# A change to a kernel

A Trainium2 kernel in raw Bass. Each change is traced through the code before it is run; then its result is given, and at the end why.

## The inputs

From the reference program:

~~~python
D_MODEL = 1024
BATCH = 1
SEQ = 256
DEPTH = 2
N_EVEN = (DEPTH + 1) // 2
N_ODD = DEPTH // 2
DIFF_HEADS = 4
DIFF_QK_DIM = 64
DIFF_V_DIM = 2 * DIFF_QK_DIM
ATTN_Q_BLOCK = 128
MOBA_HEADS = 4
MOBA_HEAD_DIM = 128
MOBA_BLOCK = 256
MOBA_TOPK = 3
MOBA_Q_CHUNK = 64
DIFF_QK_W = DIFF_HEADS * 2 * DIFF_QK_DIM
DIFF_V_W = DIFF_HEADS * DIFF_V_DIM
MOBA_W = MOBA_HEADS * MOBA_HEAD_DIM
HY_IN_W = 2 * DIFF_QK_W + DIFF_V_W + 3 * MOBA_W
HY_MIX_W = DIFF_V_W + MOBA_W
GLA_HEADS = 4
GLA_K_W = D_MODEL // 2
GLA_V_W = D_MODEL
GLA_DK = GLA_K_W // GLA_HEADS
GLA_DV = GLA_V_W // GLA_HEADS
GLA_GATE_RANK = 16
GLA_GATE_NORM = 16.0
GLA_CHUNK = 64
GLA_IN_W = 2 * GLA_K_W + 2 * GLA_V_W + GLA_GATE_RANK
D_FF = 4 * D_MODEL
ROPE_THETA = 10000.0
LN_EPS = 1e-5
RMS_EPS = 1e-5
DEEPNORM_ALPHA = (2 * DEPTH) ** 0.25
DEEPNORM_BETA = (8 * DEPTH) ** -0.25
N_MIXERS = 2
N_ATTN_LAYERS = (DEPTH + 1) // 2
N_POOL_LAYERS = DEPTH // 2
GRID_W = 64
EPS = 1e-6
HEAD_DIM = 64
N_KV_HEADS = 4
def setup_inputs(seed=0):
    out = dict(first_inputs(seed))
    for name, value in second_inputs(seed + 1).items():
        if name != "x":
            out[name + "_2"] = value
    return out
def setup_inputs(seed=0):
    import zlib
    import numpy as np
    out = dict(_drawn_inputs(seed))
    spreads = {}
    factors = {'diff_subln': 8.0,
     'gla_b_gate': 8.0,
     'gla_norm': 8.0,
     'attn_norm_2': 3.687,
     'attn_q_gain_2': 8.0,
     'attn_k_gain_2': 7.687,
     'xattn_norm_2': 7.551,
     'mem_norm_2': 5.282,
     'ffn_conv_b_2': 2.941}
    for name, (base, spread) in spreads.items():
        noise = np.random.default_rng([zlib.crc32(name.encode()), seed]).standard_normal(out[name].shape)
        drawn = base * np.exp(spread * noise) if base else spread * noise
        out[name] = jnp.asarray(drawn.astype(out[name].dtype))
    for name, factor in factors.items():
        out[name] = (out[name] * factor).astype(out[name].dtype)
    return out
~~~

## The kernel

This version passes the check below. Parts that the changes do not touch are left out, as marked.

~~~python
from contextlib import ExitStack
import numpy as np
import concourse.bass as bass
from concourse import mybir
from concourse.alu_op_type import AluOpType as ALU
ACT = mybir.ActivationFunctionType
AX = mybir.AxisListType.X
F32 = mybir.dt.float32
F32R = mybir.dt.float32r
BF16 = mybir.dt.bfloat16
U8 = mybir.dt.uint8
P = 128
D = 1024
T = 256
TT = T // P
KT = D // P
# ... lines 17 to 21 left out
EPS_RMS1 = 1e-5
EPS_RMS2 = 1e-6
LAMBDA_INIT = 0.2
# ... lines 25 to 30 left out
CH = 512
# ... lines 32 to 45 left out
A_NAT = 0
# ... lines 47 to 51 left out
XA_P, XA_PT, XA_K, XA_V = 0, 1024, 5632, 7680
# ... lines 53 to 57 left out
class Stage:
    slabs = frees = readies = 0
    def __init__(self, n, evacs, readies=0, prep=4):
        self.s0, self.f0, self.r0 = Stage.slabs, Stage.frees, Stage.readies
        Stage.slabs += n
        Stage.frees += prep + evacs
        Stage.readies += readies
# ... lines 65 to 67 left out
def plan():
    Stage.slabs = Stage.frees = Stage.readies = 0
    st = {}
# ... lines 71 to 85 left out
    st["wo"] = Stage(4, 0, 2)
# ... lines 87 to 93 stand in the diff
            fill("H")
        st[f"conv{i}"] = Stage(3 * CV_GROUPS, 2 * CV_GROUPS)
    for name, stage in st.items():
# ... lines 97 to 110 left out
def x_count(name, t=TT - 1):
    return 2 * XS.index(name) + t + 1
def norm_count(name, t=TT - 1):
    return 2 * NORMS.index(name) + t + 1
def at(i, step, k):
    return k if i is None else i * step + k
def build(nc, d):
    st, S = plan()
    out = d["out"]
    with ExitStack() as ctx:
        def sb(name, shape, dt=F32):
            return ctx.enter_context(nc.sbuf_tensor(name, shape, dt))
        def sem(name):
            return ctx.enter_context(nc.semaphore(name))
# ... lines 125 to 127 left out
        xhl = sb("xhl", [P, KT, 2, T], F32R)
        mT = sb("mT", [P, KT, 2, T], F32R)
        X = sb("X", [P, TT, D])
        xn = sb("xn", [P, TT, D])
        arena = sb("arena", [P, A_ALL])
        hh, hl = [nc.alloc_sbuf_tensor_at(name, [P, 2, 2, T], F32R, offset=nc.sbuf_base - 4 * (A_ALL - col)) for name, col in (("hh", FF_HH), ("hl", FF_HL))]
        qk = sb("qk", [P, 16, T])
# ... lines 135 to 137 left out
        zero_bf = sb("zero_bf", [P, CH], BF16)
        bfc = sb("bfc", [P, 2 * P], BF16)
        lam = sb("lam", [P, 4])
        subln = sb("subln", [P, P])
# ... lines 142 to 145 left out
        var = sb("var", [P, TT, 20])
        rstd = sb("rstd", [P, TT, 20])
        rmem = sb("rmem", [P, TT])
        mhalf = sb("mhalf", [P, 20])
# ... lines 150 to 153 left out
        mx = sb("mx", [P, TT, 24])
        nb = sb("nb", [P, TT, 24])
# ... lines 156 to 162 stand in the diff
        ident = con[:, C_IDENT:C_IDENT + P]
# ... lines 164 to 180 left out
        kv_out = ar(KV_OUT, 2, T)
# ... lines 182 to 188 stand in the diff
        lam_in = ar(HY_PT, 4, 64)
# ... lines 190 to 194 left out
        def bank2(b):
            return ps[b].rearrange("p (a t) -> p a t", t=T)
        def bank4(b):
            return ps[b].rearrange("p (a t) -> p a t", t=P)
# ... lines 199 to 205 stand in the diff
            return v.rearrange("p h (n a s) -> p (h n) a s", a=2, s=s)
        raw_loaded = [sem(f"raw_loaded{i}") for i in range(LOWS)]
        wh_ready = sem("wh_ready")
        wl_ready = sem("wl_ready")
        slab_used = sem("slab_used")
        bank_free = sem("bank_free")
        bank_ready = sem("bank_ready")
        tr_done = sem("tr_done")
        xh_done = sem("xh_done")
# ... lines 215 to 227 left out
        pool_init = sem("pool_init")
# ... lines 229 to 231 left out
        var_ready = sem("var_ready")
        mean_ready = sem("mean_ready")
        rstd_ready = sem("rstd_ready")
        x_ready = sem("x_ready")
        xn_ready = sem("xn_ready")
# ... lines 237 to 244 left out
        scores_ready = sem("scores_ready")
        nb_ready = sem("nb_ready")
        exp_done = sem("exp_done")
        moba_free = sem("moba_free")
        diff_w = sem("diff_w")
        pT_ready = sem("pT_ready")
        pT_copied = sem("pT_copied")
        wT_copied = sem("wT_copied")
        pv_done = sem("pv_done")
# ... lines 254 to 264 left out
        gla_small = sem("gla_small")
        z_ready = sem("z_ready")
# ... lines 267 to 283 left out
        mem_lo = sem("mem_lo")
# ... lines 285 to 290 stand in the diff
        py_ready = sem("py_ready")
# ... lines 292 to 294 left out
        HY_PAIRS = []
        for t in range(TT):
            HY_PAIRS += [("diff", t, h) for h in range(4)] + [("moba", t, j) for j in range(2)]
        QK_PAIRS = [("gqa", t, j) for t in range(TT) for j in range(4)]
        XA_PAIRS = [("x", t, j) for j in range(2) for t in range(TT)]
        Q_HY, Q_QK = 0, len(HY_PAIRS)
        Q_XA = [Q_QK + len(QK_PAIRS), Q_QK + len(QK_PAIRS) + len(XA_PAIRS)]
        SCALE = {"diff": 64 ** -0.5, "moba": 128 ** -0.5, "gqa": 64 ** -0.5, "x": 256 ** -0.5}
# ... lines 303 to 310 left out
        def ring(kind):
            return 2 if kind in ("x", "gqa") else 3
        def heads(kind):
            return 4 if kind == "gqa" else 2
        def score_bank(kind, slot, w):
            if kind == "gqa":
                return pall[:, 2 * slot:2 * slot + 2, :].rearrange("p u (j s) -> p j u s", s=T)
            return bank2(slot)[:, :, 0:w]
# ... lines 319 to 355 left out
        def _(pool):
# ... lines 357 to 363 left out
            def step(ins):
                order[0] += 1
                ins.then_inc(pool_order, 1)
                pool.wait_ge(pool_order, order[0])
            def norm(name, nh, scale, eps, ln=False, col=0):
                for t in range(TT):
                    pool.wait_ge(var_ready, norm_count(name, t))
                    dst = rmem[:, t:t + 1] if name == "mem" else rstd[:, t, col:col + nh]
                    src = mv[:, t, 1:2] if ln else var[:, t, col:col + nh]
                    step(nc.gpsimd.tensor_scalar(dst, src, scale, eps, ALU.mult, ALU.add))
                    nc.gpsimd.tensor_tensor(dst, dst, mhalf[:, 0:nh], ALU.pow).then_inc(rstd_ready, 1)
            def load_mem(l):
# ... lines 376 to 382 stand in the diff
                ins.then_inc(kz_ready, 1)
# ... lines 384 to 391 left out
            for l in range(2):
                for a in range(4):
                    src = d["ffn_conv_w"][l, a] if a < 3 else d["ffn_conv_b"][l]
                    nc.gpsimd.dma_start(cw_rows[:, l, a, :], src.rearrange("(j f) -> j f", f=P)).then_inc(cw_loaded, 16)
# ... lines 396 to 412 stand in the diff
            gain("ln_mix_g1", "ln_mix_b1")
# ... lines 414 to 462 left out
        def _(act):
            order = [0]
            def step(ins):
                order[0] += 1
                ins.then_inc(act_order, 1)
                act.wait_ge(act_order, order[0])
# ... lines 469 to 475 left out
            def prep(name, base=0, ts=range(TT)):
                for t in ts:
                    for half in range(2):
# ... lines 479 to 490 stand in the diff
            def copy_b(stage, j, dst, scale=1.0, base=0):
                act.wait_ge(slab_used, stage.s0 + j + 1)
                nc.scalar.activation(dst, bank2(base + j % 4), ACT.Copy, scale=scale).then_inc(bank_free, 1)
            def splits(stage, a, b):
                for j in range(a, b):
                    split(stage.s0 + j + LOOKAHEAD)
            def rms_stats(src, w, v, ts=range(TT), junk=xn):
                for t in ts:
                    act.wait_ge(w, v(t))
                    nc.scalar.activation(junk[:, t, :], src[:, t, :], ACT.Square, accum_out=var[:, t, 0:1]).then_inc(var_ready, 1)
# ... lines 501 to 521 left out
            def x_at(name):
                return lambda t: x_count(name, t)
# ... lines 524 to 536 left out
            def softmax(pairs, q0, beside=None, before=None):
# ... lines 538 to 546 left out
                for q, (kind, t, j) in enumerate(pairs, q0):
# ... lines 548 to 551 left out
                    if q >= 2:
                        act.wait_ge(pT_ready, q - 1)
                    for u in range(heads(kind)):
# ... lines 555 to 561 stand in the diff
                        before(q - q0)
# ... lines 563 to 643 left out
            nc.scalar.dma_start(con[:, C_ROPE_D:C_ALL], d["c_table"][:, C_ROPE_D:C_ALL]).then_inc(rope_loaded, 16)
# ... lines 645 to 651 stand in the diff
# ... lines 652 to 662 left out
            def diff_squares(t):
# ... lines 664 to 672 stand in the diff
# ... lines 673 to 680 left out
# ... lines 681 to 687 stand in the diff
            qk_copy(0)
            for t in range(TT):
                act.wait_ge(z_ready, t + 1)
# ... lines 691 to 738 left out
            def splits_stats(stage, x):
                rms_stats(X, x_ready, x_at(x), (0,))
                splits(stage, 1, 3)
                rms_stats(X, x_ready, x_at(x), (1,))
# ... lines 743 to 749 stand in the diff
            rms_stats(X, x_ready, x_at("ffn1"), (1,))
# ... lines 751 to 782 left out
            for l in range(2):
# ... lines 784 to 805 stand in the diff
                    g = st["kv1"]
# ... lines 807 to 810 left out
                    for b in range(4):
                        act.wait_ge(pmix_ready, b + 1)
# ... lines 813 to 823 stand in the diff
            order = [0]
            def step(ins):
                order[0] += 1
                ins.then_inc(dve_order, 1)
            def sync():
                dve.wait_ge(dve_order, order[0])
# ... lines 830 to 835 left out
            def splits(stage, a, b):
                for j in range(a, b):
                    split(stage.s0 + j + LOOKAHEAD)
# ... lines 839 to 845 left out
            def add_low(k, dst, bank, scale=1.0):
                dve.wait_ge(q_low, k + 1)
                nc.vector.scalar_tensor_tensor(dst, halves(bank)[0], scale, dst, ALU.mult, ALU.add).then_inc(bank_free, 1)
# ... lines 849 to 913 left out
            def wait_a(stage):
                def w(c, t):
                    if t == 0:
                        dve.wait_ge(bank_ready, stage.r0 + c + 1)
                    else:
                        dve.wait_ge(slab_used, stage.s0 + 2 * c + 2)
                return w
# ... lines 921 to 927 left out
            def residual(c, t, wait_ct, base=0):
                cs = slice(c * CH, (c + 1) * CH)
                wait_ct(c, t)
                ins = nc.vector.tensor_tensor(X[:, t, cs], ps[base + 2 * c + t][:, :], X[:, t, cs], ALU.add)
                if c == 1:
                    ins.then_inc(x_ready, 1)
# ... lines 934 to 945 left out
            def rms_apply(name, gain_name, src=X, dst=xn, done=xn_ready, ts=range(TT)):
                gg = gain(gain_name)
                for t in ts:
                    dve.wait_ge(rstd_ready, norm_count(name, t))
                    nc.vector.scalar_tensor_tensor(dst[:, t, :], src[:, t, :], rstd[:, t, 0:1], gg, ALU.mult, ALU.mult).then_inc(done, 1)
# ... lines 951 to 963 left out
            def softmax(pairs, q0, after, first=None):
                def post(q):
                    kind, t, j = pairs[q - q0]
                    w = width(kind, t)
                    if kind == "diff":
# ... lines 969 to 980 stand in the diff
                            dve.wait_ge(pv_done, q - 1)
# ... lines 982 to 985 left out
                        ins.then_inc(pT_copied, 1)
                for q, (kind, t, j) in enumerate(pairs, q0):
# ... lines 988 to 1001 stand in the diff
                    if q > q0:
# ... lines 1003 to 1119 left out
            for k in range(2):
                gk = qkg[:, k, :]
                step(nc.vector.tensor_tensor(ropeg[:, 2 * k, :, :], rope_x[0], gk.unsqueeze(1).to_broadcast([P, TT, 64]), ALU.mult))
                for a in range(2):
# ... lines 1124 to 1126 left out
                    for t in range(TT):
# ... lines 1128 to 1134 stand in the diff
                rope(nat[:, t, 0:1024], xn[:, 0, :], 16, 32, rope_d[0][:, t, :], rope_d[1][:, t, :]).then_inc(rope_done, 1)
# ... lines 1136 to 1145 left out
            blocks(0, HY_FILLS, fs=(1, 3))
# ... lines 1147 to 1155 stand in the diff
                sync()
# ... lines 1157 to 1164 left out
                step(nc.vector.tensor_tensor(dst, bank4(out_bank("diff", t, 0)), rstd[:, t, 0:4].unsqueeze(2).to_broadcast([P, 4, P]), ALU.mult))
                sync()
                nc.vector.tensor_tensor(dst, dst, subln[:, :].unsqueeze(1).to_broadcast([P, 4, P]), ALU.mult).then_inc(xn_ready, 1)
            def beside_hy(k):
# ... lines 1169 to 1171 left out
                    moba_out(0).then_inc(moba_free, 1)
# ... lines 1173 to 1180 stand in the diff
            prep("hy_out", ts=(1,))
# ... lines 1182 to 1196 left out
            for t in range(TT):
                dve.wait_ge(ln_done, t + 1)
                nc.vector.scalar_tensor_tensor(gg[:, t, :], ps[4 + t][:, :], 0.0, gTmp[:, t, :], ALU.min, ALU.subtract).then_inc(g_ready, 1)
            for j in range(1, 4):
                splits(g, 1 + j, 2 + j)
# ... lines 1202 to 1208 stand in the diff
                q2, k2 = two(qk[:, 0:4, :], s), two(qk[:, 4:8, :], s)
# ... lines 1210 to 1337 left out
            prep("wo", ts=(1,))
# ... lines 1339 to 1351 stand in the diff
                    step(nc.vector.reciprocal(rr[:, t, 2 * j:2 * j + 2], rs[:, t, 2 * j:2 * j + 2]))
                    sync()
# ... lines 1354 to 1370 stand in the diff
                conv(f"conv{l}", l, 2 * SQ_GROUPS + CV_GROUPS * l, 2 * CV_GROUPS * l, 2 * SQ_GROUPS + 2 * CV_GROUPS * l)
                w = wait_ffn(st[f"conv{l}"].s0 + 3 * CV_GROUPS, 2 + l)
# ... lines 1373 to 1376 left out
                if l == 0:
# ... lines 1378 to 1381 left out
                    for t in range(TT):
                        for c in range(2):
# ... lines 1384 to 1387 left out
                            ins = nc.vector.tensor_tensor(X[:, t, cs], X[:, t, cs], xn[:, t, cs], ALU.add)
# ... lines 1389 to 1395 stand in the diff
            def slab(s, i=None, step=0):
                pe.wait_ge(wl_ready, at(i, step, s + 1))
# ... lines 1398 to 1410 left out
            def chunk_a(stage, c, j, free=None, base=0, between=None, x=(xh, xl)):
                for half in range(2):
# ... lines 1413 to 1418 left out
                    for t, ks in ((0, (0, 1)), (1, (0, 1)), (0, (2, 3)), (1, (2, 3))) if s < 2 else [(t, range(4)) for t in range(TT)]:
# ... lines 1420 to 1432 left out
                        if half == 1 and t == 0 and 3 in ks:
                            ins.then_inc(bank_ready, 1)
# ... lines 1435 to 1441 stand in the diff
                    ts = slice(t * P, (t + 1) * P)
                    for c in range(2):
# ... lines 1444 to 1450 stand in the diff
                            if c == 0:
                                pe.wait_ge(bank_free, stage.f0 + 2 * t + half + 1)
# ... lines 1453 to 1540 left out
            def open_down(*banks):
                for b in banks:
                    nc.tensor.matmul(ps[b][:, :], zero_bf[:, 0:P], zero_bf[:, :], start=True, stop=False, skip_group_check=True)
# ... lines 1544 to 1563 left out
                def up(g, i=None):
                    if g:
                        pe.wait_ge(bank_free, at(i, TURN // 2, stage.f0 + g + 3))
                    slab_wide(s0 + 2 * g - 1 if g else s0, 2 * (g % 2), i=i, step=TURN, stage=None if g else stage)
# ... lines 1568 to 1597 left out
            def conv(name, base):
                stage = st[name]
                s0 = stage.s0
                def up(g, i=None):
                    s = s0 + 3 * g - 1 if g else s0
                    for a in range(2):
                        pe.wait_ge(bank_free, at(i, 8, stage.f0 + 2 * g + a + 3 if g else stage.f0 + 2 + 2 * a))
                        slab_wide(s + a, 2 * a, i=i, step=12, stage=None if g or a else stage)
# ... lines 1606 to 1615 stand in the diff
                        up(g, i)
# ... lines 1617 to 1667 left out
            def probs_T(q, kind, t, j):
                w = width(kind, t)
                p = ar(pbuf(kind)[0], 2, 2, T)[:, q % 2]
                if kind == "diff":
                    ndiff[0] += 1
# ... lines 1673 to 1680 stand in the diff
                        pe.wait_ge(pT_copied, copied[0] + 1)
                for u in range(1 if kind == "diff" else heads(kind)):
                    for k in range(w // P):
                        c = u * w + k * P
# ... lines 1685 to 1687 left out
            def values(q, kind, t, j, v, mid=None):
# ... lines 1689 to 1691 left out
                pe.wait_ge(wT_copied if kind == "diff" else pT_copied, copied[kind == "diff"])
# ... lines 1693 to 1698 stand in the diff
                    pe.wait_ge(xn_ready, xn_count("qk_heads", 0))
                bank = ps[out_bank(kind, t, j)]
                for u in range(1 if kind == "diff" else heads(kind)):
# ... lines 1702 to 1712 left out
                    for k in range(n):
# ... lines 1714 to 1720 stand in the diff
                for k, pair in enumerate(pairs):
                    a = k + n - 1
                    if a < len(pairs):
# ... lines 1724 to 1731 stand in the diff
                return lambda t: x_count(name, t)
            def xn_at(name):
                return lambda t: xn_count(name, t)
# ... lines 1735 to 1762 left out
# ... lines 1763 to 1770 stand in the diff
# ... lines 1771 to 1774 left out
# ... lines 1775 to 1786 stand in the diff
# ... lines 1787 to 1853 left out
            def first_quad():
# ... lines 1855 to 1857 left out
# ... lines 1858 to 1885 stand in the diff
# ... lines 1886 to 1900 left out
                    for t in range(TT):
                        for gr in range(4):
                            o = ps[2 * t + gr // 2][:, (gr % 2) * T:(gr % 2 + 1) * T]
                            for k in range(2):
                                ins = nc.tensor.matmul(o, mix[:, 2 * gr + k, t * P:(t + 1) * P], ar(PO_W, 8, T)[:, 2 * gr + k, :],
# ... lines 1906 to 1913 stand in the diff
# ... lines 1914 to 2021 left out
        for kind in ("mix", "ffn"):
# ... lines 2023 to 2038 left out
~~~

## The check

Each version is built for the chip and then run in the instruction-level simulator with its race detector on. The run must end, and the outputs must be finite and agree with the reference within bounds. A version can fail by a data race, a semaphore race, a deadlock, NaN or inf, wrong values, a read of memory that it has not written, or a refusal by the build. The simulator fills memory that was never written with NaN and refuses most reads of bytes that still belong to an earlier tile.

## Change 1, to the kernel above

~~~diff
--- before.py
+++ after.py
@@ -87,7 +87,7 @@
     fill("G")
     for i in range(2):
         if i:
-            st["kv1"] = Stage(6, 2 + 4, 2, 0)
+            st["kv1"] = Stage(6, 2 + 2, 2, 0)
         st[f"xq{i}"] = Stage(4, 4)
         st[f"xo{i}"] = Stage(4, 0, 2)
         if i == 0:
@@ -156,7 +156,6 @@
         rs = sb("rs", [P, TT, 24])
         rr = sb("rr", [P, TT, 24])
         qsc = sb("qsc", [P, TT, 2, 16])
-        one_row = sb("one_row", [1, P])
         pall = ctx.enter_context(nc.psum_tensor("ps", [P, 8, CH], F32))
         ps = [pall[:, i, :] for i in range(8)]
         xh, xl = xhl[:, :, 0, :], xhl[:, :, 1, :]
@@ -182,7 +181,6 @@
         at_gain = ar(AT_G, 1, D)[:, 0, :]
         qk_hi = qk[:, 8:16, :].rearrange("p a b -> p (a b)")
         wup = qk_hi[:, 0:512]
-        bgate = qk_hi[0:1, 512:1024]
         hlow = qk_hi[:, 1024:1280]
         kd = xn[:, 0, :].rearrange("p (t n) -> p t n", t=TT)
         maskbf, identbf = bfc[:, 0:P], bfc[:, P:2 * P]
@@ -199,7 +197,7 @@
         def halves(b):
             return [pall[:, b:b + 2, k * T:(k + 1) * T] for k in range(2)]
         def tr_bank(t, half, base=0, pairs=None):
-            return half if pairs == "wo" and t == 0 else base + t + 2 * half
+            return half if pairs in ("wo", "hy_out") and t == 0 else base + t + 2 * half
         def pair(s, n):
             return [v.rearrange("p (k n) -> p k n", n=n) for v in (wh[:, s % RING, :], wl[:, s % LOWS, :])]
         def two(v, s):
@@ -285,6 +283,7 @@
         fill_done = sem("fill_done")
         kv_stored = sem("kv_stored")
         kv_loaded = sem("kv_loaded")
+        last_values = sem("last_values")
         pool_loaded = sem("pool_loaded")
         pmix_ready = sem("pmix_ready")
         pmix_done = sem("pmix_done")
@@ -376,7 +375,6 @@
                 nc.gpsimd.dma_start(mem[l], d["mem"][0].rearrange("(t p) d -> p t d", p=P)).then_inc(mem_loaded, 16)
             nc.gpsimd.memset(mhalf[:, :], -0.5).then_inc(pool_init, 1)
             nc.gpsimd.memset(zero_bf[:, :], 0.0).then_inc(pool_init, 1)
-            nc.gpsimd.memset(one_row[:, :], 1.0).then_inc(pool_init, 1)
             def key_zeros(kind, js):
                 for j in js:
                     ins = nc.gpsimd.memset(key_pairs(kind, j), 0.0)
@@ -396,17 +394,25 @@
             pool.wait_ge(raw_loaded[5], 16)
             load_mem(0)
             gain("mem_norm0", "ln_mix_g0")
-            pool.wait_ge(pool_init, 3)
+            pool.wait_ge(pool_init, 2)
             norm("mem", 1, 1.0 / D, EPS_RMS2)
             pool.wait_ge(mem_normed, TT)
             gain("ln_mix_b0")
-            norm("hy_heads", 4, 1.0 / 128, EPS_RMS1)
+            for t in range(TT):
+                sums, dst = rs[:, t, 0:8:2], rstd[:, t, 0:4]
+                pool.wait_ge(diff_w, 4 * t + 4)
+                step(nc.gpsimd.tensor_tensor(sums, sums, sums, ALU.mult))
+                step(nc.gpsimd.tensor_scalar(sums, sums, P * EPS_RMS1, None, ALU.mult))
+                pool.wait_ge(var_ready, norm_count("hy_heads", t))
+                step(nc.gpsimd.tensor_tensor(dst, var[:, t, 0:4], sums, ALU.add))
+                nc.gpsimd.tensor_tensor(dst, dst, mhalf[:, 0:4], ALU.pow).then_inc(rstd_ready, 1)
             norm("ln_mix0", 1, 1.0, EPS_LN, ln=True)
             pool.wait_ge(x_ready, x_count("mix0"))
             gain("ln_ffn_g0", "ln_ffn_b0")
+            nc.gpsimd.memset(hlow[0:64, :], 1.0)
             step(nc.gpsimd.memset(wup, 0.0))
             nc.gpsimd.dma_start(qk_hi[112:128, 0:512], d["gla_w_gate_up"]).then_inc(gla_small, 16)
-            nc.gpsimd.dma_start(bgate, d["gla_b_gate"].unsqueeze(0)).then_inc(gla_small, 16)
+            nc.gpsimd.dma_start(wup[0:1, :], d["gla_b_gate"].unsqueeze(0)).then_inc(gla_small, 16)
             norm("ln_ffn0", 1, 1.0 / D, EPS_LN)
             pool.wait_ge(x_ready, x_count("ffn0"))
             nc.gpsimd.memset(arena[:, GL_ATT:GL_ATT + 1024], 0.0).then_inc(pool_init, 1)
@@ -479,12 +485,12 @@
                         act.wait_ge(tr_done, 4 * PREPS.index(name) + 2 * t + half + 1)
                         nc.scalar.activation(xh[:, 4 * half:4 * half + 4, t * P:(t + 1) * P], bank4(tr_bank(t, half, base, name)), ACT.Copy)\
                             .then_inc(xh_done, 1)
-            def copy_a(stage, k, dst, base=0):
+            def copy_a(stage, k, dst, base=0, scale=1.0):
                 s = stage.s0 + k[1]
                 act.wait_ge(bank_ready, stage.r0 + k[0] + 1)
-                nc.scalar.activation(dst(0), ps[base + 2 * (k[0] % 2)][:, :], ACT.Copy).then_inc(bank_free, 1)
+                nc.scalar.activation(dst(0), ps[base + 2 * (k[0] % 2)][:, :], ACT.Copy, scale=scale).then_inc(bank_free, 1)
                 act.wait_ge(slab_used, s + 2)
-                nc.scalar.activation(dst(1), ps[base + 2 * (k[0] % 2) + 1][:, :], ACT.Copy).then_inc(bank_free, 1)
+                nc.scalar.activation(dst(1), ps[base + 2 * (k[0] % 2) + 1][:, :], ACT.Copy, scale=scale).then_inc(bank_free, 1)
             def copy_low(stage, j, dst, bank, scale=1.0):
                 act.wait_ge(slab_used, stage.s0 + j + 1)
                 nc.scalar.activation(dst, halves(bank)[1], ACT.Copy, scale=scale).then_inc(q_low, 1)
@@ -555,7 +561,7 @@
                         sc = score_bank(kind, (q - q0) % ring(kind), w)
                         ins = nc.scalar.activation(ar(pa, 2, heads(kind), T)[:, q % 2, u, 0:w], sc[:, u // 2, u % 2, :] if kind == "gqa" else sc[:, u, :], ACT.Exp,
                                                    bias=nb[:, t, c + u:c + u + 1],
-                                                   scale=qsc[:, t, 0, c + u:c + u + 1] if kind == "gqa" else SCALE[kind],
+                                                   scale=qsc[:, t, 0, c + u:c + u + 1] if kind == "gqa" else 1.0,
                                                    accum_out=rs[:, t, c + u:c + u + 1])
                     ins.then_inc(exp_done, 1)
                     if before:
@@ -645,7 +651,8 @@
             g = st["hy_in"]
             nat = ar(A_NAT, TT, 3072)
             def copy_nat(c):
-                copy_a(g, (c, 2 * c), lambda t: nat[:, t, c * CH:(c + 1) * CH])
+                copy_a(g, (c, 2 * c), lambda t: nat[:, t, c * CH:(c + 1) * CH],
+                       scale={0: SCALE["diff"], 2: SCALE["moba"]}.get(c, 1.0))
             for c in range(5):
                 splits(g, 2 * c, 2 * c + 2)
                 if c == 4:
@@ -664,9 +671,10 @@
                 act.wait_ge(pv_done, Q_HY + 6 * t + 4)
                 nc.scalar.activation(ar(HY_SQ, TT, CH)[:, t, :], ps[out_bank("diff", t, 0)][:, :], ACT.Square).then_inc(sq_done, 1)
             softmax(HY_PAIRS, Q_HY, lambda k: diff_squares(0) if k == 6 else None, lambda k: copy_nat(5) if k == 1 else None)
+            prep("hy_out", ts=(0,))
             diff_squares(1)
             splits(st["hy_out"], 0, 1)
-            prep("hy_out")
+            prep("hy_out", ts=(1,))
             splits(st["hy_out"], 1, 4)
             splits(st["fillA"], 0, 1)
             prep("ffn0")
@@ -681,7 +689,7 @@
             g = st["gla"]
             splits(g, 0, 1)
             act.wait_ge(slab_used, g.s0 + 1)
-            nc.scalar.activation(hlow, bank2(2)[:, 1, :], ACT.Copy).then_inc(bank_free, 1)
+            nc.scalar.activation(hlow[64:P, :], bank2(2)[64:P, 1, :], ACT.Copy).then_inc(bank_free, 1)
             def qk_copy(j):
                 splits(g, 1 + j, 2 + j)
                 copy_low(g, 1 + j, qk[:, 2 * j:2 * j + 2, :], 2 * (j % 2), P ** -0.5 if j < 2 else 1.0)
@@ -743,7 +751,14 @@
             def keys(j):
                 copy_b(st["kv1"], j, xk[:, 4 + 2 * j:6 + 2 * j, :])
             def mem_values(c):
-                copy_a(st["kv1"], (c, 2 + 2 * c), lambda t: ar(XA_V, TT, D)[:, t, c * CH:(c + 1) * CH], base=4)
+                g = st["kv1"]
+                for t in range(TT):
+                    if t:
+                        act.wait_ge(slab_used, g.s0 + 4 + 2 * c)
+                    else:
+                        act.wait_ge(bank_ready, g.r0 + c + 1)
+                    nc.scalar.activation(ar(XA_V, TT, D)[:, t, c * CH:(c + 1) * CH], ps[4 + 2 * c + t][:, :], ACT.Copy)\
+                        .then_inc(last_values if c else bank_free, 1)
             ln_squares(1)
             rms_stats(X, x_ready, x_at("ffn1"), (0,))
             splits(st["ffn1"], 2 * SQ_GROUPS - 1, 2 * SQ_GROUPS)
@@ -784,22 +799,46 @@
                 if l == 0:
                     splits(st["wo"], 3, 4)
                     splits(st["fillG"], 0, 1)
-                prep(f"xq{l}")
-                if l == 0:
+                    prep("xq0")
                     fill_out("G")
                 g = st[f"xq{l}"]
-                for j in range(4):
+                def queries(j):
+                    copy_low(g, j, qk[:, 2 * j:2 * j + 2, :], 2 * j, SCALE["x"])
+                def exps_x(k):
+                    _, t, j = XA_PAIRS[k]
+                    q = Q_XA[l] + k
+                    act.wait_ge(nb_ready, q + 1)
+                    if k >= 2:
+                        act.wait_ge(pT_ready, q - 1)
+                    for u in range(2):
+                        h = 2 * j + u
+                        ins = nc.scalar.activation(ar(XA_P, 2, 2, T)[:, q % 2, u, :], bank2(k % 2)[:, u, :], ACT.Exp,
+                                                   bias=nb[:, t, h:h + 1], accum_out=rs[:, t, h:h + 1])
+                    ins.then_inc(exp_done, 1)
+                for j in range(3):
                     splits(g, j, j + 1)
-                    copy_low(g, j, qk[:, 2 * j:2 * j + 2, :], 2 * j)
+                    queries(j)
+                splits(g, 3, 4)
+                exps_x(0)
+                exps_x(1)
+                queries(3)
                 splits(st[f"xo{l}"], 0, 1)
-                softmax(XA_PAIRS, Q_XA[l])
+                exps_x(2)
+                exps_x(3)
                 prep(f"xo{l}")
-                splits_stats(st[f"xo{l}"], f"xo{l}")
-                splits(st[f"xo{l}"], 3, 4)
                 if l == 0:
+                    splits_stats(st["xo0"], "xo0")
+                    splits(st["xo0"], 3, 4)
                     splits(st["fillH"], 0, 1)
-                prep(f"conv{l}")
+                else:
+                    rms_stats(X, x_ready, x_at("xo1"), (0,))
+                    splits(st["xo1"], 1, 3)
+                    prep("conv1", base=4, ts=(0,))
+                    rms_stats(X, x_ready, x_at("xo1"), (1,))
+                    splits(st["xo1"], 3, 4)
+                    prep("conv1", base=4, ts=(1,))
                 if l == 0:
+                    prep("conv0")
                     fill_out("H")
                 conv(f"conv{l}", l, 2 * SQ_GROUPS + CV_GROUPS * l, 2 * CV_GROUPS * l)
                 if l == 0:
@@ -813,11 +852,13 @@
                         nc.scalar.activation(mix[:, 2 * b:2 * b + 2, :], bank2(4 + b), ACT.Copy).then_inc(pmix_done, 1)
                     splits(g, 2, 3)
                     rms_stats(X, x_ready, x_at("pool"))
+                    nc.scalar.activation(lam[:, 0:1], lam[:, 1:2], ACT.Exp, scale=0.0)
                     splits(g, 3, 4)
                     mem_values(0)
-                    splits(g, 4, 6)
+                    splits(g, 4, 5)
+                    prep("xq1")
+                    splits(g, 5, 6)
                     mem_values(1)
-                    nc.scalar.activation(lam[:, 0:1], lam[:, 1:2], ACT.Exp, scale=0.0)
             rms_stats(X, x_ready, x_at("conv1"))
         @block.vector
         def _(dve):
@@ -969,12 +1010,11 @@
                         c = cols(kind, j)
                         p = ar(pbuf(kind)[0], 2, 2, T)[:, q % 2]
                         dve.wait_ge(exp_done, q + 1)
-                        step(nc.vector.reciprocal(rr[:, t, c:c + 2], rs[:, t, c:c + 2]))
+                        step(nc.vector.scalar_tensor_tensor(rr[:, t, c:c + 1], rs[:, t, c:c + 1], rs[:, t, c + 1:c + 2], lam[:, 2:3],
+                                                            ALU.mult, ALU.mult))
                         sync()
-                        step(nc.vector.tensor_scalar(p[:, 1, 0:w], p[:, 1, 0:w], rr[:, t, c + 1:c + 2], lam[:, 2:3], ALU.mult, ALU.mult))
-                        sync()
-                        nc.vector.scalar_tensor_tensor(p[:, 0, 0:w], p[:, 0, 0:w], rr[:, t, c:c + 1], p[:, 1, 0:w],
-                                                       ALU.mult, ALU.subtract).then_inc(diff_w, 1)
+                        nc.vector.scalar_tensor_tensor(p[:, 0, 0:w], p[:, 1, 0:w], rr[:, t, c:c + 1], p[:, 0, 0:w],
+                                                       ALU.mult, ALU.add).then_inc(diff_w, 1)
                     else:
                         dve.wait_ge(pT_ready, q + 1)
                         if q >= 2:
@@ -988,14 +1028,14 @@
                     w = width(kind, t)
                     c = cols(kind, j)
                     dve.wait_ge(scores_ready, q + 1)
-                    most = mx[:, t, c:c + heads(kind)]
-                    step(nc.vector.tensor_reduce(most.rearrange("p (j u) -> p j u", u=2) if kind == "gqa" else most,
-                                                 score_bank(kind, (q - q0) % ring(kind), w), AX, ALU.max))
-                    sync()
+                    sc = score_bank(kind, (q - q0) % ring(kind), w)
                     if kind == "gqa":
+                        most = mx[:, t, c:c + 4]
+                        step(nc.vector.tensor_reduce(most.rearrange("p (j u) -> p j u", u=2), sc, AX, ALU.max))
+                        sync()
                         ins = nc.vector.tensor_tensor(nb[:, t, c:c + 4], most, qsc[:, t, 1, c:c + 4], ALU.mult)
                     else:
-                        ins = nc.vector.tensor_scalar(nb[:, t, c:c + 2], mx[:, t, c:c + 2], -SCALE[kind], None, ALU.mult)
+                        ins = nc.vector.tensor_reduce(nb[:, t, c:c + 2], sc, AX, ALU.max, negate=True)
                     ins.then_inc(nb_ready, 1)
                     if first and q == q0:
                         first()
@@ -1128,7 +1168,7 @@
                         so = ropeg[:, 2 * k + 1, t, :].rearrange("p (x b h) -> p x b h", b=2, h=16)[:, :, a, :]
                         si = rope_x[1][:, t, :].rearrange("p (x b h) -> p x b h", b=2, h=16)[:, :, a, :]
                         step(nc.vector.tensor_tensor(so, si, gs, ALU.mult))
-            step(nc.vector.tensor_scalar(subln[:, :], subln[:, :], 1.0 - LAMBDA_INIT, None, ALU.mult))
+            step(nc.vector.tensor_scalar(subln[:, :], subln[:, :], (1.0 - LAMBDA_INIT) * P ** 0.5, None, ALU.mult))
             splits(g, 4, 6)
             dve.wait_ge(bank_free, g.f0 + 4 + 4)
             for t in range(TT):
@@ -1147,9 +1187,9 @@
             splits(g, 10, 11)
             blocks(0, HY_FILLS, fs=(5, 7))
             dve.wait_ge(lam_exp, 1)
-            step(nc.vector.tensor_tensor(lam[:, 2:3], lam[:, 0:1], lam[:, 1:2], ALU.subtract))
+            step(nc.vector.tensor_tensor(lam[:, 2:3], lam[:, 1:2], lam[:, 0:1], ALU.subtract))
             sync()
-            step(nc.vector.tensor_scalar(lam[:, 2:3], lam[:, 2:3], LAMBDA_INIT, None, ALU.add))
+            step(nc.vector.tensor_scalar(lam[:, 2:3], lam[:, 2:3], LAMBDA_INIT, None, ALU.subtract))
             def moba_out(t):
                 dve.wait_ge(pv_done, Q_HY + 6 * t + 6)
                 step(nc.vector.reciprocal(rr[:, t, 8:12], rs[:, t, 8:12]))
@@ -1173,8 +1213,8 @@
                 if k == 7:
                     diff_out(0)
             softmax(HY_PAIRS, Q_HY, beside_hy, lambda: splits(g, 11, 12))
+            prep("hy_out", ts=(0,))
             diff_sums(1)
-            prep("hy_out", ts=(0,))
             moba_out(1)
             diff_out(1)
             splits(st["hy_out"], 0, 1)
@@ -1202,7 +1242,7 @@
                 qk_sum(j)
             dve.wait_ge(bank_free, g.f0 + 9)
             att = ar(GL_ATT, TT, 4, P)
-            dve.wait_ge(pool_init, 4)
+            dve.wait_ge(pool_init, 3)
             def decayed(lv):
                 s = (LEVELS + [P])[lv - 1]
                 z2, e2 = two(ar(GL_Z, 2, 4, T)[:, lv % 2], s), two(gE[:, lv % 2], s)
@@ -1339,13 +1379,22 @@
             mem_prep(1)
             residual_rms(st["wo"], "xattn0", "xattn_norm0")
             for l in range(2):
-                prep(f"xq{l}")
                 if l == 0:
+                    prep("xq0")
                     splits(st["wo"], 3, 4)
                     splits(st["fillG"], 0, 1)
-                for j in range(4):
-                    splits(st[f"xq{l}"], j, j + 1)
-                    add_low(4 + 4 * l + j, qk[:, 2 * j:2 * j + 2, :], 2 * j)
+                def queries(j):
+                    add_low(4 + 4 * l + j, qk[:, 2 * j:2 * j + 2, :], 2 * j, SCALE["x"])
+                def most_x(k):
+                    _, t, j = XA_PAIRS[k]
+                    dve.wait_ge(scores_ready, Q_XA[l] + k + 1)
+                    nc.vector.tensor_reduce(nb[:, t, 2 * j:2 * j + 2], bank2(k % 2), AX, ALU.max, negate=True).then_inc(nb_ready, 1)
+                def copy_x(k):
+                    q = Q_XA[l] + k
+                    dve.wait_ge(pT_ready, q + 1)
+                    if k >= 2:
+                        dve.wait_ge(pv_done, q - 1)
+                    nc.vector.tensor_copy(ar(XA_PT, 2, CH)[:, q % 2, :], ps[2 + q % 2][:, :]).then_inc(pT_copied, 1)
                 def xa_after(t, j):
                     k = XA_PAIRS.index(("x", t, j))
                     dve.wait_ge(pv_done, Q_XA[l] + k + 1)
@@ -1354,17 +1403,42 @@
                     ins = heads_out(xn[:, t, j * CH:(j + 1) * CH], ps[4 + 2 * t + j][:, :], 2 * j, 2, T, t)
                     if j == 1:
                         ins.then_inc(xn_ready, 1)
-                softmax(XA_PAIRS, Q_XA[l], lambda k: xa_after(0, 0) if k == 0 else None)
-                for t in range(TT):
-                    if t:
-                        xa_after(t, 0)
-                    xa_after(t, 1)
-                    prep(f"xo{l}", ts=(t,))
-                    if t == 0:
-                        splits(st[f"xo{l}"], 0, 1)
-                residual_rms(st[f"xo{l}"], f"ffn{l}", f"ffn_norm{l}")
-                prep(f"conv{l}")
-                splits(st[f"xo{l}"], 3, 4)
+                for j in range(3):
+                    splits(st[f"xq{l}"], j, j + 1)
+                    queries(j)
+                most_x(0)
+                most_x(1)
+                splits(st[f"xq{l}"], 3, 4)
+                copy_x(0)
+                queries(3)
+                copy_x(1)
+                splits(st[f"xo{l}"], 0, 1)
+                most_x(2)
+                xa_after(0, 0)
+                most_x(3)
+                copy_x(2)
+                copy_x(3)
+                xa_after(1, 0)
+                xa_after(0, 1)
+                prep(f"xo{l}", ts=(0,))
+                xa_after(1, 1)
+                prep(f"xo{l}", ts=(1,))
+                if l == 0:
+                    residual_rms(st["xo0"], "ffn0", "ffn_norm0")
+                    prep("conv0")
+                    splits(st["xo0"], 3, 4)
+                else:
+                    w = wait_a(st["xo1"])
+                    residual(0, 0, w), residual(1, 0, w)
+                    rms_apply("ffn1", "ffn_norm1", ts=(0,))
+                    splits(st["xo1"], 1, 2)
+                    residual(0, 1, w)
+                    splits(st["xo1"], 2, 3)
+                    prep("conv1", base=4, ts=(0,))
+                    residual(1, 1, w)
+                    rms_apply("ffn1", "ffn_norm1", ts=(1,))
+                    prep("conv1", base=4, ts=(1,))
+                    splits(st["xo1"], 3, 4)
                 if l == 0:
                     splits(st["fillH"], 0, 1)
                     dve.wait_ge(cw_done, 1)
@@ -1389,7 +1463,9 @@
                         ins.then_inc(x_ready, 1)
                     splits(g, 2, 3)
                     rms_apply("xattn1", "xattn_norm1")
-                    splits(g, 3, 6)
+                    splits(g, 3, 5)
+                    prep("xq1")
+                    splits(g, 5, 6)
             rms_apply("final", "final_norm")
         @block.tensor
         def _(pe):
@@ -1435,7 +1511,7 @@
                     ins.then_inc(slab_used, 1)
                     if between:
                         between(half)
-            def project_out(stage, src, w, v, between=None, first=True):
+            def project_out(stage, src, w, v, between=None, first=True, at_c=0):
                 if first:
                     prep(src, w, v, ts=(0,))
                 for t in range(TT):
@@ -1444,7 +1520,7 @@
                         for half in range(2):
                             if (t, c, half) == (0, 1, 1):
                                 prep(src, w, v, ts=(1,))
-                            if between and (t, c, half) == (1, 0, 1):
+                            if between and (t, c, half) == (1, at_c, 1):
                                 between()
                             s = stage.s0 + 2 * c + half
                             slab(s)
@@ -1606,10 +1682,54 @@
                 def down(g, i=None, last=False):
                     pe.wait_ge(hid_lo, at(i, 4, base + g + 1))
                     slab_down(s0 + 3 * g + 4 if not last else s0 + 3 * g + 2, g % 2, i, 12, last)
-                open_down(4, 5, 6)
-                up(0)
-                pe.wait_ge(fill_done, 10)
-                open_down(7)
+                def open_up(*banks):
+                    for b in banks:
+                        nc.tensor.matmul(ps[b][:, :], zero_bf[:, 0:P], zero_bf[:, :], start=True, stop=False, skip_group_check=True)
+                def tile_high(e, a, t):
+                    wa = pair(s0 + e, T)[0]
+                    ts = slice(t * P, (t + 1) * P)
+                    for kt in range(KT):
+                        ins = nc.tensor.matmul(bank2(2 * e + a)[:, :, ts], wa[:, kt, a * P:(a + 1) * P], xhl[:, kt, :, ts], start=False,
+                                               stop=t == 1 and kt == KT - 1, skip_group_check=True)
+                    return ins
+                def tile_low(e, t):
+                    wb = pair(s0 + e, T)[1]
+                    ts = slice(t * P, (t + 1) * P)
+                    for a in range(2):
+                        for kt in range(KT):
+                            nc.tensor.matmul(bank2(2 * e + a)[:, 0, ts], wb[:, kt, a * P:(a + 1) * P], xh[:, kt, ts], start=False, stop=False,
+                                             skip_group_check=True)
+                def up_by_token():
+                    open_up(0, 2)
+                    pe.wait_ge(wh_ready, s0 + 2)
+                    pe.wait_ge(bank_free, stage.f0 + 2)
+                    tile_high(0, 0, 0)
+                    tile_high(1, 0, 0)
+                    pe.wait_ge(x_ready, x_count("xo1"))
+                    open_up(1, 3)
+                    tile_high(0, 1, 0)
+                    tile_high(1, 1, 0)
+                    slab(s0)
+                    tile_low(0, 0)
+                    prep(xn, xn_ready, xn_at("ffn1"), base=4, ts=(1,))
+                    slab(s0 + 1)
+                    tile_low(1, 0)
+                    pe.wait_ge(xh_done, 4 * stage.prep + 4)
+                    for e in range(2):
+                        tile_low(e, 1)
+                    pe.wait_ge(bank_free, stage.f0 + 4)
+                    for e in range(2):
+                        for a in range(2):
+                            ins = tile_high(e, a, 1)
+                        ins.then_inc(slab_used, 1)
+                if name == "conv0":
+                    open_down(4, 5, 6)
+                    up(0)
+                    pe.wait_ge(fill_done, 10)
+                    open_down(7)
+                else:
+                    up_by_token()
+                    open_down(4, 5, 6, 7)
                 n = (CV_GROUPS - 1) // 4
                 with pe.Fori(0, n) as i:
                     for g in range(1, 5):
@@ -1673,8 +1793,6 @@
                     pe.wait_ge(diff_w, ndiff[0])
                 else:
                     pe.wait_ge(exp_done, q + 1)
-                if kind == "x" and j == 0:
-                    pe.wait_ge(bank_free, st[f"xq{int(q >= Q_XA[1])}"].f0 + 4 + 3 + t)
                 if kind == "gqa":
                     p = ar(QK_P, 2, 4, T)[:, q % 2]
                     if q > Q_QK:
@@ -1693,6 +1811,8 @@
                 n = w // P
                 if kind == "moba" and t:
                     pe.wait_ge(moba_free, 1)
+                if kind == "x" and j == 0:
+                    pe.wait_ge(bank_free, st[f"xq{int(q >= Q_XA[1])}"].f0 + 4 + 3 + t)
                 if kind == "gqa" and t and j == 0:
                     pe.wait_ge(half_out, 1)
                 if kind == "gqa" and t and j == 2:
@@ -1714,7 +1834,7 @@
                         c = u * w + k * P
                         ins = nc.tensor.matmul(o, pT[:, c:c + P], v[:, k, vc:vc + vw], start=(k == 0), stop=(k == n - 1))
                 ins.then_inc(pv_done, 1)
-            def attention(pairs, q0, v, started=0, before_last=None, in_last=None):
+            def attention(pairs, q0, v, started=0, before_last=None, in_last=None, first_values=None):
                 n = ring(pairs[0][0])
                 for k in range(started, n - 1):
                     scores(q0 + k, k, *pairs[k])
@@ -1724,8 +1844,11 @@
                         scores(q0 + a, a % n, *pairs[a])
                     if before_last and k == len(pairs) - 1:
                         before_last()
+                    if k == 1 and first_values:
+                        first_values()
+                        values(q0, *pairs[0], v)
                     probs_T(q0 + k, *pair)
-                    if k:
+                    if k > (1 if first_values else 0):
                         values(q0 + k - 1, *pairs[k - 1], v)
                 values(q0 + len(pairs) - 1, *pairs[-1], v, in_last)
             def x_at(name):
@@ -1763,8 +1886,8 @@
             chunk_a(st["hy_in"], 5, 10, between=first_scores)
             pe.wait_ge(bank_free, st["hy_in"].f0 + 4 + 12)
             blocks_done(0, HY_FILLS)
-            attention(HY_PAIRS, Q_HY, nat, started=2)
-            project_out(st["hy_out"], xn, xn_ready, xn_at("hy_heads"))
+            attention(HY_PAIRS, Q_HY, nat, started=2, before_last=lambda: prep(xn, xn_ready, xn_at("hy_heads"), ts=(0,), pairs="hy_out"))
+            project_out(st["hy_out"], xn, xn_ready, xn_at("hy_heads"), first=False)
             fill("A", mid=lambda: prep(X, x_ready, x_at("mix0"), ts=(0,)))
             prep(X, x_ready, x_at("mix0"), ts=(1,))
             ffn("ffn0", 0, 1)
@@ -1775,12 +1898,10 @@
             slab_up(g.s0, 2, tiles=(1,), stage=g)
             slab_wide(g.s0 + 1, 0)
             pe.wait_ge(gla_small, 32)
-            pe.wait_ge(pool_init, 3)
             pe.wait_ge(bank_free, g.f0 + 5)
             pe.wait_ge(fill_done, 2)
             for t in range(TT):
-                nc.tensor.matmul(ps[4 + t][:, :], one_row[:, :], bgate, start=True, stop=False)
-                nc.tensor.matmul(ps[4 + t][:, :], hlow[:, t * P:(t + 1) * P], wup, start=False, stop=True).then_inc(z_ready, 1)
+                nc.tensor.matmul(ps[4 + t][:, :], hlow[:, t * P:(t + 1) * P], wup, start=True, stop=True).then_inc(z_ready, 1)
             slab_wide(g.s0 + 2, 2)
             pe.wait_ge(bank_free, g.f0 + 6)
             slab_wide(g.s0 + 3, 0)
@@ -1858,28 +1979,46 @@
                 qk_blocks(range(4, 6), bank=4)
             fill("F", 1, mid=first_quad)
             blocks_done(8, QK_FILLS)
-            pe.wait_ge(fill_done, 8)
-            attention(QK_PAIRS, Q_QK, nat, started=1, before_last=lambda: prep(xn, xn_ready, xn_at("qk_heads"), ts=(0,), pairs="wo"))
+            attention(QK_PAIRS, Q_QK, nat, started=1, first_values=lambda: pe.wait_ge(fill_done, 8), before_last=lambda: prep(xn, xn_ready, xn_at("qk_heads"), ts=(0,), pairs="wo"))
             project_out(st["wo"], xn, xn_ready, xn_at("qk_heads"), lambda: mem_prep(1), first=False)
             for l in range(2):
                 g = st[f"xq{l}"]
                 if l == 0:
                     fill("G", mid=lambda: prep(xn, xn_ready, xn_at("xattn0"), ts=(0,)))
-                prep(xn, xn_ready, xn_at(f"xattn{l}"), ts=range(1 - l, TT))
-                for j in range(4):
+                    prep(xn, xn_ready, xn_at("xattn0"), ts=(1,))
+                def scores_x(k):
+                    scores(Q_XA[l] + k, k % 2, *XA_PAIRS[k])
+                def probs_x(k):
+                    probs_T(Q_XA[l] + k, *XA_PAIRS[k])
+                def values_x(k, mid=None):
+                    values(Q_XA[l] + k, *XA_PAIRS[k], ar(XA_V, TT, D), mid)
+                for j in range(3):
                     slab_wide(g.s0 + j, 2 * j, stage=None if j else g)
-                    if j == 2:
-                        if l == 0:
-                            pe.wait_ge(kv_loaded, 16)
-                        scores(Q_XA[l], 0, *XA_PAIRS[0])
                 if l == 0:
+                    pe.wait_ge(kv_loaded, 16)
                     pe.wait_ge(fill_done, 9)
-                attention(XA_PAIRS, Q_XA[l], ar(XA_V, TT, D), started=1,
-                          in_last=lambda: prep(xn, xn_ready, xn_at(f"x_heads{l}"), ts=(0,)))
-                project_out(st[f"xo{l}"], xn, xn_ready, xn_at(f"x_heads{l}"), first=False)
+                else:
+                    pe.wait_ge(last_values, TT)
+                scores_x(0)
+                scores_x(1)
+                slab_wide(g.s0 + 3, 6)
+                probs_x(0)
+                probs_x(1)
+                values_x(0)
+                scores_x(2)
+                scores_x(3)
+                values_x(1)
+                probs_x(2)
+                probs_x(3)
+                values_x(2)
+                values_x(3, lambda: prep(xn, xn_ready, xn_at(f"x_heads{l}"), ts=(0,)))
                 if l == 0:
+                    project_out(st["xo0"], xn, xn_ready, xn_at("x_heads0"), first=False)
                     fill("H", mid=lambda: prep(xn, xn_ready, xn_at("ffn0"), ts=(0,)))
-                prep(xn, xn_ready, xn_at(f"ffn{l}"), warm=14 * l, ts=range(1 - l, TT))
+                    prep(xn, xn_ready, xn_at("ffn0"), ts=(1,))
+                else:
+                    project_out(st["xo1"], xn, xn_ready, xn_at("x_heads1"), first=False, at_c=1,
+                                between=lambda: prep(xn, xn_ready, xn_at("ffn1"), base=4, ts=(0,)))
                 conv(f"conv{l}", 2 * SQ_GROUPS + CV_GROUPS * l)
                 if l == 0:
                     for j in range(2):
@@ -1906,8 +2045,12 @@
                                                        start=(k == 0), stop=(k == 1))
                             if gr % 2:
                                 ins.then_inc(py_ready, 1)
+                    def queries_T(half):
+                        if half == 0:
+                            prep(xn, xn_ready, xn_at("xattn1"))
                     for c in range(2):
-                        chunk_a(st["kv1"], c, 2 + 2 * c, free=st["kv1"].f0 - 2, base=4, x=(mT[:, :, 0, :], mT[:, :, 1, :]))
+                        chunk_a(st["kv1"], c, 2 + 2 * c, free=st["kv1"].f0 - 2, base=4, x=(mT[:, :, 0, :], mT[:, :, 1, :]),
+                                between=queries_T if c else None)
 def constants():
     f = np.float32
     def rope(dim):
~~~

### Trace

1. Hunks in order.
- `plan`: `kv1` frees 2+4 become 2+2.
- `one_row` and `bgate` go; `wup` row 0 takes the bias.
- `tr_bank`: "hy_out" with t=0 uses banks 0 and 1. New semaphore `last_values`.
- Pool: two early `pool_init` memsets instead of three; `hy_heads` statistics rewritten over `rs[:, t, 0:8:2]`; memset of `hlow[0:64]`.
- ACT: `copy_a` gains `scale`; exp scale becomes 1.0; `copy_nat` scales chunks 0 and 2; hy_out prep is split; `hlow` copy covers rows 64..127; `mem_values` uses `last_values`; cross attention is unrolled; xq1 and conv1 preps move.
- DVE: diff weights rewritten; `nb` from a negated reduce; `subln` times sqrt(128); `lam` negated; cross attention, xo1 and conv1 reordered; `pool_init` wait 4 becomes 3.
- PE: `at_c`, `up_by_token`, `first_values`, `before_last` on HY, one gate matmul per t, unrolled cross attention, `queries_T`.

2. `kv1` frees. `keys(0)` and `keys(1)` give 2 `bank_free`, `mem_values(0)` gives 2, and `mem_values(1)` gives 2 `last_values`. The total 2+2 matches the Stage, so later `f0` values agree. PE waits `last_values` for TT=2 before `scores_x(0)`; both increments exist. Banks: `chunk_a` c=1 with base 4 writes 6 and 7, and the copy reads `ps[4 + 2*c + t]`, which is 6 and 7. They agree.

3. Could xq1's slab j=2 overwrite banks 4 and 5 while `mem_values(0)` still reads them? ACT runs `mem_values(0)` before `prep("xq1")`, and its queue is strict FIFO. The first xq1 slab needs the prepared activations that this prep writes, so the read is earlier provided `slab_wide(..., stage=g)` waits on `xh_done`; that body is left out. Nothing printed contradicts it.

4. Gate bias. Pool runs `memset(hlow[0:64, :], 1.0)` without an increment, then `step(memset(wup))`, then two DMAs of 16 each to `gla_small`. Is the first memset finished when PE passes `pe.wait_ge(gla_small, 32)`? The Trainium skill's GPSIMD page says each core starts an instruction after finishing its share of the one before, so completion of the `wup` memset on all cores covers the `hlow` memset. The `step` waits for that before the DMAs are issued.
Values: row 0 of `hlow` is 1 and row 0 of `wup` is the bias; rows 1..63 meet zero rows; rows 64..127 come from the copy, and 112..127 meet the gate weights. The sum is bias plus product. The ACT copy starts at partition 64 on both sides. `start=True, stop=True` is right for a single matmul.

5. `pool_init`: `mhalf` and `zero_bf` make 2, the later arena memset makes 3. Pool waits 2, DVE waits 3, and PE's wait of 3 belonged to `one_row`. Any other use in left-out lines cannot be checked. The printed counts close.

6. HY prep at the last pair. Ring 3 puts k=9, 10, 11 in banks 0, 1, 2. At k=11 PE has already run `probs_T(10)`, which waited `exp_done` 11, so exps 0..10 are finished and banks 0 and 1 are idle. Exp 11 reads bank 2, a different bank. Does this deadlock? The prep waits for `xn` t=0, which DVE finishes in `beside_hy` k=7 through `diff_out(0)`. That needs `rstd_ready` from Pool, which needs `diff_w` 4 and `var_ready` for t=0; both precede. PE then waits `exp_done` 12, and ACT issues exp 11 before its own prep. No cycle appears.

7. Pool's in-place square of `rs[:, t, 0:8:2]`: DVE's last diff read for t is ordered by `diff_w` 4t+4, and ACT's accumulators for the other t or for moba columns 8..11 are other bytes. The tensor_scalar and the power are separated by `step`. No race.

8. Scaling of scores. Queries are now multiplied beforehand (`SCALE["diff"]` on chunk 0, `SCALE["moba"]` on chunk 2), so exp with scale 1.0 and bias equal to the negated maximum agrees. In cross attention `copy_low` and `add_low` both carry `SCALE["x"]`, so high and low parts match.

9. Diff algebra. ACT writes `rs` with plain exponential sums; call them s0 and s1. The wanted weights are p0/s0 − lambda·p1/s1. The new code keeps a factor s0: p0 + r·p1, where r must equal −lambda·s0/s1. `lam[:, 2:3]` is now `lam1 − lam0 − LAMBDA_INIT`, which is −lambda, so the sign and the final `ALU.add` are right.
The normalisation agrees with an overall s0: Pool forms sum + 128·eps·s0², raises it to −0.5, and `subln` carries the missing sqrt(128). So every other part assumes a pure factor s0.

10. What does the code give for r? `scalar_tensor_tensor(rr[c], rs[c], rs[c+1], lam[:, 2:3], ALU.mult, ALU.mult)`. The operand order is dst, in0, scalar, in1, op0, op1, as in `rms_apply`. Hence r = s0·s1·(−lambda): a product where a quotient is needed. Is `rs[c+1]` inverted anywhere first? The printed exp writes it through `accum_out`; the old `reciprocal` of `rs` is removed, and between `dve.wait_ge(exp_done, q + 1)` and this instruction nothing alters it. So the p1 term is too large by s1².

11. Size by hand. Row 0 has one visible key, s1 = 1, and is correct. For a row with 100 keys and s1 about 30, the second term is 900 times too large. After the RMS normalisation the head is essentially the negated second attention, with the first map lost. `diff_subln` is multiplied by 8, so these heads weigh heavily in `hy_out` and in X. The products stay below 256·256 and their squares far below the fp32 limit, so no inf.

12. Remaining places. `open_up` zeroes banks 0..3 with `start=True`, and `tile_high`/`tile_low` accumulate with `start=False`; four stages of `bank_free` waits precede them. Conv1's t=0 prep uses base 4, so banks 4 and 6. `residual(0,0)` and `residual(1,0)` read xo1's banks 0 and 2, and t=1 reads 1 and 3, so opening 1 and 3 waits for `x_ready` of xo1. Opening 4..7 comes after `up_by_token`, whose `xh_done` wait of `4 * stage.prep + 4` follows ACT's transposed-bank reads. The DVE side rests on left-out counts and on the `bank_free` waits.
Cross attention order: ACT exps 0, 1, queries 3, exps 2, 3; PE scores 0, 1, slab 3, probs 0, 1, values 0, scores 2; DVE maxima 0, 1, copy 0, queries 3, copy 1, most 2. Each wait has an earlier increment.

13. Forecast: no printed line leads to a build refusal, a hang or a race before the end. The product of sums in step 10 happens on every schedule for nearly every row and stays finite. The run should end with finite outputs that miss the reference.

Verdict before the run: it gives wrong values (chance of passing: 4 in 100).

### Result

The version deadlocked.

~~~text
DeadlockException: Deadlock detected!
simulate(): machine quiescent with 37 timeline(s) still parked — deadlock:
  core 0 I-1510: parked on SemWait { wait: SyncWait { sync_type: semaphore, id: 147, ant_name: Some("nb_ready"), wait_mode: sem_ge_imm, wait_value: Some(16), wait_reg: None }, receive_overhead_ns: 4 }
  core 0 I-288: parked on SemWait { wait: SyncWait { sync_type: semaphore, id: 108, ant_name: Some("slab_used"), wait_mode: sem_ge_imm, wait_value: Some(112), wait_reg: None }, receive_overhead_ns: 0 }
  core 0 I-3665: parked on SemWait { wait: SyncWait { sync_type: semaphore, id: 151, ant_name: Some("pT_ready"), wait_mode: sem_ge_imm, wait_value: Some(14), wait_reg: None }, receive_overhead_ns: 11 }
  core 0 I-640: parked on SemWait { wait: SyncWait { sync_type: semaphore, id: 182, ant_name: Some("mem_normed"), wait_mode: sem_ge_imm, wait_value: Some(4), wait_reg: None }, receive_overhead_ns: 8 }
  core 0 I-8317: parked on SemWait { wait: SyncWait { sync_type: semaphore, id: 152, ant_name: Some("pT_copied"), wait_mode: sem_ge_imm, wait_value: Some(6), wait_reg: None }, receive_overhead_ns: 29 }
[cut]
~~~

## Trying a fix

The printed part of the message (its end is cut) shows PE parked on `pT_copied` 6, DVE on `pT_ready` 14, ACT on `nb_ready` 16. The four moba pairs give `pT_copied` 4; pair 12 gives 5, pair 13 gives 6. With `first_values`, `values(q0, ...)` runs before `probs_T(13)` and likely advances `copied[0]` to 5. `probs_T` then waits `copied[0] + 1` = 6: pair 13's own copy, which needs `pT_ready` 14 from that same `probs_T`. DVE therefore never issues pair 15's maximum, `nb_ready` 16. The early `values` call set this off. The wait must name the preceding pair's copy, 4 + q − `Q_QK`, whatever the call order; this keeps the new order. Step 10's product, not yet reached by a comparison, also needs `rs[c + 1]` inverted.

~~~diff
--- before.py
+++ after.py
@@ -1011,5 +1011,7 @@
                         p = ar(pbuf(kind)[0], 2, 2, T)[:, q % 2]
                         dve.wait_ge(exp_done, q + 1)
-                        step(nc.vector.scalar_tensor_tensor(rr[:, t, c:c + 1], rs[:, t, c:c + 1], rs[:, t, c + 1:c + 2], lam[:, 2:3],
+                        step(nc.vector.reciprocal(rr[:, t, c + 1:c + 2], rs[:, t, c + 1:c + 2]))
+                        sync()
+                        step(nc.vector.scalar_tensor_tensor(rr[:, t, c:c + 1], rs[:, t, c:c + 1], rr[:, t, c + 1:c + 2], lam[:, 2:3],
                                                             ALU.mult, ALU.mult))
                         sync()
@@ -1797,5 +1799,5 @@
                     p = ar(QK_P, 2, 4, T)[:, q % 2]
                     if q > Q_QK:
-                        pe.wait_ge(pT_copied, copied[0] + 1)
+                        pe.wait_ge(pT_copied, 4 + q - Q_QK)
                 for u in range(1 if kind == "diff" else heads(kind)):
                     for k in range(w // P):
~~~

Pair 13 now waits for 5, which pair 12's copy supplies; later grouped pairs keep their former counts. The reciprocal writes a separate column of `rr`, and `sync` orders its reader, so the weight becomes −lambda·s0/s1 as the normalisation expects. No other semaphore total changes. The remaining risk lies past the old stop: unrolled cross attention, the `conv1` reordering and left-out waits have not yet run. The two closed faults make passing more likely than not. Chance of passing: 72 in 100.

The patched version passed the check.

The run confirms a cure: it ends and the outputs agree, though the patched version was not run on a chip. No run tested either hunk alone, so the reciprocal rests on step 10's arithmetic. The message names no engine; the printed waits on these semaphores tell which engine each is. That `copied[0]` advances in `values` was a guess at left-out lines; the stop at `pT_copied` 6, with `pT_ready` 14 still awaited, bears it out. "No other semaphore total changes" is false: the added `step` does `ins.then_inc(dve_order, 1)` for each of eight diff pairs. The early `values` call stays.

## Why change 1 failed

The rule comes from the code: `probs_T` may wait only for a copy whose own transposes PE has already issued. The buffer it guards needs the copy of the pair before, nothing later.

Before the change, `probs_T(q0 + k, *pair)` always stood ahead of `values(q0 + k - 1, *pairs[k - 1], v)`. The build-time count in `copied[0] + 1` was therefore always one pair behind and named the previous pair's copy. That call order was the only protection; nothing in the wait itself names the pair. An expression in `q` does not depend on it.

A chip would hang too: the Trainium skill's hang page lists unsatisfiable semaphore waits as a cause.

The trace in hindsight. No step visited `first_values`; step 1 only names it. Step 12 says "Each wait has an earlier increment" of cross attention alone, and the patched run, which leaves that order as it was, ends. Step 13 is false in forecasting no hang anywhere before the end. Following the calls of `attention` for k=1 would have shown the fault.

Steps 9 to 11 found a second fault by hand: a product of sums where a quotient is needed. The hang ended the run before any output was compared, so its effect on the result was not shown. The patched version takes a `reciprocal` of `rs[:, t, c + 1:c + 2]` first.

Step 12's "four stages of `bank_free` waits precede them" is also wrong: `open_up(0, 2)` precedes the first `bank_free` wait in `up_by_token`. Those banks are ordered by the `xn_at("ffn1")` prep for t=0, since DVE issues both t=0 residuals before that `rms_apply`.

To carry over. When calls that advance a build-time counter are reordered, recompute every wait that reads it on each trip that the new order touches, and check that the count asked for can be reached without anything that the waiting engine issues after the wait.
